# A change to a kernel

A Trainium2 kernel in raw Bass. Each change is traced through the code before it is run; then its result is given, and at the end why.

## The inputs

From the reference program:

~~~python
D_MODEL = 1024
BATCH = 1
SEQ = 256
DEPTH = 2
GRID_W = 64
CTX_LEN = 256
NORM_EPS = 1e-6
RW_HEAD_DIM = 64
RW_DIM = D_MODEL // 2
RW_HEADS = RW_DIM // RW_HEAD_DIM
RW_LORA_W = 32
RW_LORA_A = 32
RW_LORA_G = 96
RW_GN_EPS = 64e-5
RW_COLS = 3 * RW_DIM + 2 * RW_LORA_W + 2 * RW_LORA_A + RW_LORA_G
RW_SPLITS = (RW_DIM, 2 * RW_DIM, 3 * RW_DIM, 3 * RW_DIM + 2 * RW_LORA_W, 3 * RW_DIM + 2 * RW_LORA_W + 2 * RW_LORA_A)
MB_HEAD_DIM = 64
MB_DIM = D_MODEL // 2
MB_HEADS = MB_DIM // MB_HEAD_DIM
MB_GROUPS = 2
MB_STATE = 128
MB_CONV = 5
MB_CHUNK = 128
MB_XBC = MB_DIM + 2 * MB_GROUPS * MB_STATE
MB_COLS = MB_DIM + MB_XBC + 2 * MB_HEADS
MB_SPLITS = (MB_DIM, MB_DIM + MB_XBC)
MIX_IN = RW_COLS + MB_COLS
MIX_OUT = RW_DIM + MB_DIM
NA_HEAD_DIM = 64
NA_HEADS = D_MODEL // NA_HEAD_DIM
NA_KH = 8
NA_KW = 16
NA_QB = 16
NA_KB = 32
D_FF = 2816
N_EXPERTS = 8
TOP_K = 2
CONV_WIDTH = 3
D_CONV = 512
N_DIFF_HEADS = 4
DIFF_QK_DIM = 64
DIFF_V_DIM = 128
N_FOURIER_GROUPS = 8
def setup_inputs(seed=0):
    out = dict(first_inputs(seed))
    for name, value in second_inputs(seed + 1).items():
        if name != "x":
            out[name + "_2"] = value
    return out
def setup_inputs(seed=0):
    import zlib
    import numpy as np
    out = dict(_drawn_inputs(seed))
    spreads = {}
    factors = {'rw_w_up': 5.039,
     'rw_k_k': 2.896,
     'rw_k_a': 2.956,
     'rw_gn_w': 5.097,
     'rw_gn_b': 19.76,
     'mb_conv_b': 4.258,
     'mb_d': 4.603,
     'mb_norm_w': 2.811,
     'na_rpb': 27.257,
     'moe_router_b': 17.977,
     'ctx_2': 3.707,
     'ada_b_2': 5.807,
     'lambda_qk_2': 8.0,
     'subln_g_2': 8.0}
    for name, (base, spread) in spreads.items():
        noise = np.random.default_rng([zlib.crc32(name.encode()), seed]).standard_normal(out[name].shape)
        drawn = base * np.exp(spread * noise) if base else spread * noise
        out[name] = jnp.asarray(drawn.astype(out[name].dtype))
    for name, factor in factors.items():
        out[name] = (out[name] * factor).astype(out[name].dtype)
    return out
~~~

## The kernel

This version passes the check below. Parts that the changes do not touch are left out, as marked.

~~~python
import math
from contextlib import ExitStack
import numpy as np
import concourse.bass as bass
from concourse import mybir
F32 = mybir.dt.float32
ALU = mybir.AluOpType
ACT = mybir.ActivationFunctionType
AX = mybir.AxisListType
P = 128
D = 1024
KT = D // P
TC = 256
TL = 256
T = TC + TL
NCH = T // P
CTX, LAT = slice(0, TC), slice(TC, T)
# ... lines 18 to 50 left out
def pairs_of(g):
    return [n for n, group in enumerate(GROUP_OF) if group == g]
# ... lines 53 to 69 left out
CONSTS = [("ident", 128), ("mean", 128), ("head", 128), ("upper", 128), ("upper_in", 128),
# ... lines 71 to 73 left out
          ("first", 64), ("ones", 128), ("count", 128), ("heads", 128), ("one", 64)]
# ... lines 75 to 83 left out
def constants():
# ... lines 85 to 88 left out
    c["mean"] = np.full((P, P), 1.0 / D)
    c["ones"] = np.ones((P, P))
# ... lines 91 to 107 left out
    norm = 1 / math.sqrt(TL * P)
    c["dft_c"] = (norm * np.cos(ang)).reshape(2, P, TL).transpose(1, 0, 2).reshape(P, 512)
    c["dft_s"] = (-norm * np.sin(ang)).reshape(2, P, TL).transpose(1, 0, 2).reshape(P, 512)
    half = 16
# ... lines 112 to 173 left out
    def did(self, engine, *names):
        self.count[engine] = self.count.get(engine, 0) + 1
        for name in names:
            assert (engine, name) not in self.values, (engine, name)
            self.values[engine, name] = self.count[engine]
        return 1
    def at(self, engine, name):
        return 1 if self.known is None else self.known[engine, name]
# ... lines 182 to 188 left out
def build(nc, w, out, counts, stop="end"):
    did, at, now = counts.did, counts.at, counts.now
    PE, AC, VE, GP = "tensor", "scalar", "vector", "gpsimd"
    PEM, ACM, VEM = "tensor, experts", "scalar, experts", "vector, experts"
    slots, first = plan_slots(w)
    with ExitStack() as ctx:
        def sb(name, cols, *shape):
            t = ctx.enter_context(nc.sbuf_tensor(name, [P, cols], F32))
            return t[:, :]
        def sem(name):
            return ctx.enter_context(nc.semaphore(name))
# ... lines 200 to 211 left out
        hT, aT, mix = (cut(t, 0, KT, T) for t in (h_t, a_t, mix_t))
# ... lines 213 to 219 left out
        bank = [ctx.enter_context(nc.psum_tensor(f"bank{b}", [P, 512], F32))[:, :] for b in range(8)]
        def const(name, width=128):
            return consts[:, CO[name]:CO[name] + width]
# ... lines 223 to 234 left out
        pe_done, act_done, vec_done = sem("pe_done"), sem("act_done"), sem("vec_done")
# ... lines 236 to 241 left out
        block_info = ctx.enter_context(nc.sbuf_tensor("block_info", [1, 16], mybir.dt.int32))[:, :]
# ... lines 243 to 336 left out
        ac_ = cut(arena, 0, GROUPS_OF, 256)
        hid = cut(arena, 768, 2, GROUPS_OF, PART)
        gT = cut(arena, 2880, 2, GROUPS_OF, PART)
        yp, pgt = cut(arena, 5184, GROUPS_OF, 256), cut(arena, 5952, GROUPS_OF, 256)
        pm, pgw = cut(arena, 6720, 2, CAP), cut(arena, 6912, GROUPS_OF, 2, P)
        sgm = [cut(arena, 7680 + PART * i, PART) for i in range(2)]
        atok = cut(arena, 8384, 2, D)
        m_slots = [ring_t[:, MCOLS * i:MCOLS * i + MCOLS] for i in range(12)]
        m_slots += [arena[:, 13056 + MCOLS * i:13056 + MCOLS * i + MCOLS] for i in range(2)]
        UP_BANKS = ((0, 1, 2, 3, 4, 5), (6, 7, 0, 1, 2, 3))
        Y_BANKS = (6, 7, 5)
        lg, gates, ge, rank, chosen = (cut(small, 16 * i, 2, NE) for i in range(5))
        cmp_, cm2 = cut(small, 80, 2, NE, NE), cut(small, 208, 2, NE, NE)
        mx, sm = small[:, 336:338], small[:, 338:340]
        place = cut(small, 340, 2, NE)
        over, order = small[:, 356:372], small[:, 372:388]
        posb, gateb = cut(small, 388, 2, 14), cut(small, 416, 2, 14)
        which, w_pick, info = cut(small, 444, EXTRA, 16), cut(small, 524, EXTRA, 16), small[:, 604:620]
        place_past = cut(small, 620, 2, 2, NE)
        gb = cut(arena, 0, 4, TL)
        gc = cut(arena, 1024, 4, TL)
        vp = cut(arena, 2048, 4, TL + 2)
        q2, k2 = cut(arena, 3080, 4, TL), cut(arena, 4104, 4, T)
        v2 = cut(arena, 6152, NCH, 512)
        p2 = cut(arena, 8200, 2, 2, T)
        pt2 = cut(arena, 10248, 2, NCH, P)
        o2 = cut(arena, 11272, 8, P)
        DIFF_UNITS = [(hd, qt) for hd in range(4) for qt in range(2)]
        neg2, sum2, rec2 = (cut(small, 300 + 16 * i, 8, 2) for i in range(3))
        ratio2, ss2, scale2 = (small[:, 348 + 8 * i:356 + 8 * i] for i in range(3))
        rt = cut(arena, 12296, 2, TL)
        pd = cut(arena, 12808, 2, T)
        lamv = small[:, 0:8]
        lprod = cut(small, 16, 4, 64)
        G2 = cut(arena, 0, F2T, TL)
        fab = cut(arena, 0, 2, KT, 256)
        MODULATED = {0: (0, 0, 0), 1: (0, 0, 3), 2: (0, 1, 0), 3: (0, 1, 3), 5: (1, 0, 0),
                     7: (1, 0, 3), 9: (1, 1, 0), 11: (1, 1, 3), 13: (1, 0, 0)}
        GS = {0: 0, 1: 1, 2: 2, 3: 3, 5: 4, 7: 5, 9: 6, 11: 7, 13: 4}
        AFFINE = {6: 0, 8: 8, 10: 16, 12: 24}
        CENTRED = {st: hT if st == 13 else aT for st in (5, 6, 7, 8, 9, 10, 11, 12, 13)}
# ... lines 378 to 383 stand in the diff
        raw_row, wide_row = cut(arena, 8200, 5, TL), cut(arena, 14848, 2, TL)
        relu_row = cut(arena, 15360, 2, TL)
        weights_of = cut(arena, 13840, F2T, 4)
        moment = cut(arena, 14080, 2, KT, 32)
        token_row = cut(arena, 14592, TL)
        bias_c, bias_sq = arena[:, 14000:14008], arena[:, 14008:14016]
        bias_sum, bias_ms = arena[:, 14016:14017], arena[:, 14017:14018]
        tok = cut(arena, 14020, 10, 2)
        picks, token_sum = cut(arena, 14040, 3, 2), cut(arena, 14046, 2, 4)
        RAW_BANKS = (4, 5, 6, 7, 2, 3)
        R_, R2_, NRE_, A_, NAM_ = range(5)
        RESIDUALS = {6: "out2", 8: ("mlp", 0), 10: "fourier", 12: ("mlp", 1)}
        block = ctx.enter_context(nc.Block())
        @block.sync
        def _(sy):
            ada_src = w["w_ada"][0].rearrange("(k p) n -> p k n", p=P)
            sy.dma_start(cols, w["cols"]).then_inc(cols_in, 16)
            sy.dma_start(hT[:, :, CTX], w["ctxT"].rearrange("(k p) n -> p k n", p=P)).then_inc(h_in, 16)
            sy.dma_start(hT[:, :, LAT], w["xT"].rearrange("(k p) n -> p k n", p=P)).then_inc(h_in, 16)
            sy.dma_start(consts[:, 0:EARLY], w["consts"][:, 0:EARLY]).then_inc(consts_in, 16)
            for k in range(KT):
                sy.dma_start(ada_first[k], ada_src[:, k, 0:ADA_COLS]).then_inc(ada_in[k], 16)
            def ada_pair_in(u):
                if u:
                    sy.wait_ge(pe_done, at(PE, ("ada pair", u - 1)))
                else:
                    sy.wait_ge(vec_done, at(VE, ("norm", 0, KT - 1)))
                k, n0 = 2 * (u % 4), ADA_COLS * (1 + u // 4)
                sy.dma_start(ada_pair, ada_src[:, k:k + 2, n0:n0 + ADA_COLS]).then_inc(ada_more, 16)
            def load(s):
                old = s - RING
                if old < 0:
                    sy.wait_ge(pe_done, at(PE, ("ada", 3 if s < 2 else KT - 1)))
                else:
                    sy.wait_ge(pe_done, at(PE, ("slot", old)))
                sy.dma_start(slot(s), slots[s][2]).then_inc(w_full[s % RING], 16)
            def chunk_in(i):
                n, half = i // 2, i % 2
                b, layer = LATER[n // ADA]
                if i >= CHUNKS:
                    sy.wait_ge(vec_done, at(VE, ("chunk", i - CHUNKS)))
# ... lines 425 to 436 left out
            while s < len(slots):
# ... lines 438 to 458 left out
                if s == first["ffn"]:
                    sy.wait_ge(pe_done, at(PE, ("y", 15)))
                    for sl, name in ((CTX, "ctxT"), (LAT, "xT")):
                        sy.dma_start(hT[:, :, sl], w[name].rearrange("(k p) n -> p k n", p=P)
# ... lines 463 to 504 left out
                        expert = sy.value_load(block_info[0:1, bass.ds(e, 1)], min_val=0,
                                               max_val=NE - 1)
                        block_in(e, expert)
                    sy.wait_ge(pe_moe, blocks * per + per)
                load(s)
                if s == first["qkv"] + 11:
                    sy.wait_ge(vec_done, at(VE, ("norm", 2, KT - 1)))
                    sy.dma_start(hT[:, :, CTX], w["ctx2T"].rearrange("(k p) n -> p k n", p=P)
                                 ).then_inc(ctx2_in, 16)
                s += 1
            for k in range(0, KT, 2):
                sy.wait_ge(act_done, at(AC, ("norm", 12, k + 1, 1)))
                sy.dma_start(out.rearrange("(k p) n -> p k n", p=P)[:, k:k + 2, :], hT[:, k:k + 2, LAT]
                             ).then_inc(stored, 16)
            sy.wait_ge(stored, 4 * 16)
        @block.tensor
        def _(pe):
            mm = nc.tensor.matmul
            def full(s):
                pe.wait_ge(w_full[s % RING], filled(s))
                return slot(s)
            def add_tile(name, st, k, tile, b):
                i = mm(bank[b][:, 0:tile.shape[-1]], const("mean"), tile, start=(k == 0), stop=(k == KT - 1))
                if k == KT - 1:
                    i.then_inc(pe_done, did(PE, (name, st)))
            def square_in(st, sl, k):
                pe.wait_ge(act_done, at(AC, ("square", st, k)))
                add_tile("norm sum", st, k, SQUARES[st][:, k, sl], SUM_BANK[st])
            def two_in(name, st, acc, last, b):
                pe.wait_ge(pool_done, at(GP, (name, st)))
                n = acc.shape[-1]
                mm(bank[b][:, 0:n], const("mean"), acc, start=True, stop=False)
                if name == "norm sum":
                    pe.wait_ge(act_done, at(AC, ("square", st, KT - 1)))
                else:
                    pe.wait_ge(vec_done, at(VE, (RESIDUALS[st], KT - 1)))
                mm(bank[b][:, 0:n], const("mean"), last, start=False, stop=True
                   ).then_inc(pe_done, did(PE, (name, st)))
            def squares_two(st, sl):
                two_in("norm sum", st, SQUARES[st][:, 0, sl], SQUARES[st][:, KT - 1, sl], SUM_BANK[st])
            def residual_means(st):
                two_in("norm mean", st, partial, hT[:, KT - 1, LAT], 1)
# ... lines 547 to 552 stand in the diff
                    add_tile("norm mean", st, k, hT[:, k, LAT], 1)
            def keep_busy(n):
                for _ in range(n):
                    mm(bank[7][:, 0:256], ident, const("cs128", 256), start=True, stop=True,
                       skip_group_check=True)
            def normed(st, k):
                pe.wait_ge(act_done, at(AC, ("norm", st, k, 1)))
            def product(name, s0, n_slots, rhs, sl, banks, before, of=None, then=None):
                n = sl.stop - sl.start
                j = 0
                for s in range(s0, s0 + n_slots):
                    ws = full(s)
                    for t in range(2):
                        b = banks[j % len(banks)]
                        if j >= len(banks):
                            before(j - len(banks))
                        for k in range(KT):
                            if j == 0 and of is not None:
                                normed(of, k)
                            i = mm(bank[b][:, 0:n], ws[:, k, t * P:t * P + P], rhs[:, k, sl],
                                   start=(k == 0), stop=(k == KT - 1))
                        marks = [(name, j)] + ([("slot", s)] if t else [])
                        i.then_inc(pe_done, did(PE, *marks))
                        if then is not None and j:
                            then(j - 1)
                        j += 1
                if then is not None:
                    then(j - 1)
            def ada_tiles(k, ws, first_k, last_k):
                for t in range(4):
                    i = mm(bank[7][32 * t:32 * t + 2, :], csil[:, 0, k, :], ws[:, 512 * t:512 * t + 512],
                           start=first_k, stop=last_k, skip_group_check=True)
                return i
            def ada_turned(r):
                pe.wait_ge(act_done, at(AC, ("ada rows", r)))
                pick = ident[0:98, :].rearrange("p (t c) -> p t c", c=32)[:, :, 0:2]
                for q in range(4):
                    i = mm(bank[6][:, 8 * q:8 * q + 8], ada_rows[:, q * P:q * P + P], pick,
                           start=True, stop=True, skip_group_check=True)
                i.then_inc(pe_done, did(PE, ("ada turned", r)))
            def ada_pair_tiles(u):
# ... lines 594 to 601 left out
            squares_in(0, slice(0, T))
# ... lines 603 to 610 left out
            for c in range(NCH):
                for k in range(KT):
                    if c == 0:
                        normed(0, k)
# ... lines 615 to 826 left out
            def grown(name, u, p, by, i, halves=(0,)):
                t_ = half_of(TD, i, p, 0)
                for half in halves:
# ... lines 830 to 981 left out
            for j in range(FT):
                for i_, kind in enumerate(("ffn1", "ffn3")):
# ... lines 984 to 988 left out
                    for k in range(KT):
                        if j == 0 and i_ == 0:
                            normed(1, k)
# ... lines 992 to 1079 left out
            pe.wait_ge(pool_done, at(GP, ("norm mean", 13)))
            mm(bank[2][:, 0:TC], const("mean"), tmpB[:, CTX], start=True, stop=True
               ).then_inc(pe_done, did(PE, ("norm mean", 13)))
# ... lines 1083 to 1091 left out
            mm(bank[7][:, 0:8], const("ones"), const("count", 8), start=True, stop=True
# ... lines 1093 to 1095 left out
            for c in range(2):
                for k in range(KT):
                    if c == 0:
                        normed(3, k)
# ... lines 1100 to 1113 left out
            mm(bank[6][:, 8:16], const("ones"), chosen[:, 0, :], start=False, stop=True,
               skip_group_check=True)
            for c in range(2):
                i = mm(bank[6][:, 16:24], const("ones"), chosen[:, c, :], start=(c == 0),
# ... lines 1118 to 1173 left out
                        if k < KT - 1:
                            i.then_inc(pe_moe, mark(PEM, ("up", p, k)))
                for n, (p, c) in enumerate(DOWN):
                    ws = landed(32 + n)
                    for g in range(GROUPS_OF):
                        if n == 0 and g == 0:
                            of_vec(("gT", 0, 2))
                            of_vec(("hid", 1, 0))
                        if c == 0 and p == 1:
                            of_vec(("gT", 1, g))
                        for q in range(4):
                            i = mm(bank[Y_BANKS[g]][32 * q:32 * q + 32, 0:256],
                                   gT[:, p, g, 32 * c:32 * c + 32],
                                   ws[:, 256 * q:256 * q + 256], start=(n == 0),
                                   stop=(n == len(DOWN) - 1), skip_group_check=True)
                    i.then_inc(pe_moe, mark(PEM, ("down", n)))
                    if n == 7:
                        of_vec(("hid", 1, 2))
                        of_act_last(("y", 2))
                        outputs_back().then_inc(pe_moe, mark(PEM, "back"))
                    if n == 14:
                        of_vec(("h", KT - 1))
                        of_vec("Pg")
                        for g in range(GROUPS_OF):
                            for c in range(2):
                                i = nc.tensor.transpose(bank[1 + g // 2][:, 256 * (g % 2) + c * P:
                                                                         256 * (g % 2) + c * P + P],
                                                        pgw[:, g, c, :], ident)
                        i.then_inc(pe_moe, mark(PEM, "gates turned"))
                    if n == 16:
                        of_vec("P")
                        gather().then_inc(pe_moe, mark(PEM, "gather"))
            def marked(engine, *names):
                return 1
            for e in range(NE - 1):
                expert_block(e, marked)
            pe.wait_ge(vec_done, at(VE, "blocks"))
            blocks = pe.value_load(block_info[0:1, 13:14], min_val=NE, max_val=NE + EXTRA)
            with pe.Fori(NE - 1, blocks) as e:
                expert_block(e, did)
            counts.values[PEM, ("per", "moe")] = counts.count[PEM] - per
# ... lines 1215 to 1221 stand in the diff
                for k in range(KT):
                    i = mm(bank[6 + j // 2][:, o:o + 256], ws[:, k, j % 2 * P:j % 2 * P + P], aT[:, k, CTX],
# ... lines 1224 to 1245 stand in the diff
                    pe.wait_ge(vec_done, at(VE, ("rope", n - 2)))
                pe.wait_ge(act_done, at(AC, ("k2", n) if n < 4 else ("in2", n + 4)))
                mm(bank[6 + n % 2][:, 0:TL], const("turn"), src, start=True, stop=True
                   ).then_inc(pe_done, did(PE, ("turn", n)))
            for j in range(4):
                s = first["kv2"] + j // 2
                ws = full(s)
                if j >= 2:
                    pe.wait_ge(act_done, at(AC, ("k2", j - 2)))
                for k in range(KT):
                    if j == 0:
                        normed(5, k)
                    i = mm(bank[2 + j % 2][:, 0:TL], ws[:, k, j % 2 * P:j % 2 * P + P], aT[:, k, LAT],
                           start=(k == 0), stop=(k == KT - 1))
                i.then_inc(pe_done, did(PE, ("k2", j), *([("slot", s)] if j % 2 else [])))
            for n in range(4):
                half, c = n // 2, 2 + n % 2
                s = first["kv2"] + 2 + half
                ws = full(s)
                pe.wait_ge(act_done, at(AC, ("v2 ctx", n) if n < 2 else ("v2", n - 2)))
                for k in range(KT):
                    i = mm(bank[5 - n % 2][:, 0:256], aT[:, k, c * P:c * P + P], ws[:, k, :],
                           start=(k == 0), stop=(k == KT - 1))
                i.then_inc(pe_done, did(PE, ("v2", n), *([("slot", s)] if c == 3 else [])))
                turn(n)
            pe.wait_ge(act_done, at(AC, ("k2", 3)))
            product("in2", first["in2"], 8, aT, LAT, [2, 3],
                    lambda j: pe.wait_ge(act_done, at(AC, ("in2", j))),
                    then=lambda j: turn(j - 4) if 8 <= j < 12 else None)
            pe.wait_ge(act_done, at(AC, ("in2", 15)))
            pe.wait_ge(vec_done, at(VE, ("rope", 7)))
            def scores2(w_):
                hd, qt = DIFF_UNITS[w_]
                for cp in range(2):
                    hp = slice(64 * cp, 64 * cp + 64)
                    if w_ >= 2:
                        pe.wait_ge(act_done, at(AC, ("exp2", w_ - 2, cp)))
                    i = mm(bank[2 * (w_ % 2) + cp], q2[hp, hd, qt * P:qt * P + P], k2[hp, hd, :],
                           start=True, stop=True)
                i.then_inc(pe_done, did(PE, ("s2", w_)))
            def weights_turned2(w_):
# ... lines 1287 to 1290 left out
            def values2(w_):
# ... lines 1292 to 1296 left out
                for m in range(NCH):
                    i = mm(bank[6 + w_ % 2][:, o:o + P], pt2[:, w_ % 2, m, :], v2[:, m, hd * P:hd * P + P],
# ... lines 1299 to 1315 left out
            def outwards(name, s0, st, rhs):
                mm(bank[1][:, 0:KT], const("mean"), col("ln_b_2", AFFINE[st], KT), start=True, stop=True
                   ).then_inc(pe_done, did(PE, ("bias mean", st)))
                def bias_square(j):
                    if j == 1:
                        pe.wait_ge(vec_done, at(VE, ("bias sq", st)))
                        mm(bank[1][:, KT:2 * KT], const("mean"), bias_sq, start=True, stop=True
# ... lines 1323 to 1337 left out
            def token_sums(post):
                for part, of in enumerate((lambda k: centred[:, k, :], lambda k: mix[:, k, LAT])):
                    for k in range(KT):
                        if part:
                            pe.wait_ge(act_done, at(AC, ("square", post, k)))
# ... lines 1343 to 1364 left out
            def mlp(i, st):
# ... lines 1366 to 1390 left out
                squares_in(st + 1, LAT)
# ... lines 1392 to 1394 left out
            mean_after(9, 8)
            squares_in(9, LAT)
            keep_busy(7)
            n = 0
            for c in range(2):
                for g in range(0, KT, 2):
                    if n >= 2:
                        pe.wait_ge(act_done, at(AC, ("fab", n - 2)))
                    for m in range(2):
                        if c == 0:
                            normed(9, g + m)
                        i = mm(bank[2 + n % 2][:, 256 * m:256 * m + 256],
                               aT[:, g + m, TC + c * P:TC + c * P + P], const("cs128", 256),
                               start=True, stop=True, skip_group_check=True)
                    i.then_inc(pe_done, did(PE, ("fab", n)))
                    n += 1
            pe.wait_ge(act_done, at(AC, ("fab", 7)))
            dft = (cut(const("dft_c", 512), 0, 2, TL), cut(const("dft_s", 512), 0, 2, TL))
            for g in range(KT):
                if g >= 2:
                    pe.wait_ge(act_done, at(AC, ("fm", g - 2)))
                for c in range(2):
                    for part in range(2):
                        i = mm(bank[4 + g % 2][:, 0:TL], fab[:, c, g, part * P:part * P + P],
                               dft[part][:, c, :], start=(c + part == 0), stop=(c + part == 2))
                i.then_inc(pe_done, did(PE, ("fm", g)))
            pe.wait_ge(act_done, at(AC, ("fm", KT - 1)))
            outwards("fourier", first["fourier"], 10, mix)
            mlp(1, 11)
        @block.scalar
        def _(ac):
            act = nc.scalar.activation
            def square(st, sl, k):
                src = CENTRED[st] if st in CENTRED else hT
                act(SQUARES[st][:, k, sl], src[:, k, sl], ACT.Square
                    ).then_inc(act_done, did(AC, ("square", st, k)))
            def squares_after(st, sl, name):
                for k in range(KT):
                    ac.wait_ge(vec_done, at(VE, (name, k)))
                    square(st, sl, k)
            def root(st, sl):
                n = sl.stop - sl.start
                ac.wait_ge(vec_done, at(VE, ("var", st)))
                act(tmpB[:, 0:n], tmpA[:, 0:n], ACT.Sqrt).then_inc(act_done, did(AC, ("sqrt", st)))
            def centred_squares(st, sl):
# ... lines 1440 to 1445 stand in the diff
                    ac.wait_ge(pe_done, at(PE, ("ada", KT - 1)))
                    ada_rows_out(0)
                    ac.wait_ge(vec_done, at(VE, ("gs", 0)))
                apply(st, sl)
            def apply(st, sl):
                for k in range(KT):
                    ac.wait_ge(vec_done, at(VE, ("norm", st, k)))
                    for s in range(2):
                        if SEQS[s].start < sl.start or SEQS[s].stop > sl.stop:
                            continue
                        dst, bias = aT, 0.0
                        if st in MODULATED:
                            scale, bias = gs[:, GS[st], k, s:s + 1], mod(*MODULATED[st], k, s)
                        elif st in AFFINE:
                            dst = hT
                            scale = col("ln_g_2", AFFINE[st] + k)
                            bias = col("ln_b_2", AFFINE[st] + k)
                        else:
                            dst, scale = hT, col("norm_final", k)
                        src = hT if st == 13 else aT
                        act(dst[:, k, SEQS[s]], src[:, k, SEQS[s]], ACT.Identity, bias=bias,
                            scale=scale).then_inc(act_done, did(AC, ("norm", st, k, s)))
            def copy(name, dst, src, scale=1.0):
                act(dst, src, ACT.Copy, scale=scale).then_inc(act_done, did(AC, name))
            def ada_rows_out(r):
                copy(("ada rows", r), ada_rows, bank[7][0:98, :])
            ac.wait_ge(cols_in, 16)
            for i, name in enumerate(("c_ctx", "c", "c_ctx_2", "c_2")):
                act(csil[:, i // 2, :, i % 2], col(name, 0, 8), ACT.Silu
                    ).then_inc(act_done, did(AC, ("cond", i)))
            ac.wait_ge(h_in, 2 * 16)
            for k in range(KT):
                square(0, slice(0, T), k)
            norm(0, slice(0, T))
            ac.wait_ge(pe_done, at(PE, ("zg", 0)))
            for c in range(NCH):
                act(zg[:, c, 0:256], bank[2 + c][:, 0:256], ACT.Silu).then_inc(act_done, did(AC, ("zg", 0, c)))
            for c in range(NCH):
                ac.wait_ge(pe_done, at(PE, ("zg dt", c)))
                ac.wait_ge(vec_done, at(VE, "dt_raw" if c == NCH - 1 else ("dt_raw", c)))
                act(zg[:, c, 256:512], bank[DT_BANKS[c]][:, 0:256], ACT.Silu
                    ).then_inc(act_done, did(AC, ("zg", 1, c)))
            ac.wait_ge(vec_done, at(VE, "xpad edges"))
            def xbc_copy(j):
                ac.wait_ge(pe_done, at(PE, ("xbc", j)))
                copy(("xbc", j), xpad[:, j, :, 2:TC + 2],
# ... lines 1492 to 1567 left out
            for c in range(NCH):
                ac.wait_ge(pe_done, at(PE, ("vt", c)))
                copy(("vt", c), vt[:, c, :], bank[LATE_BANKS[1][c]])
            for j in range(4):
                ac.wait_ge(pe_done, at(PE, ("gate", j)))
                copy(("gate", j), gate[:, j, :], bank[LATE_BANKS[0][j]])
# ... lines 1574 to 1582 left out
            def out_of(name, u, b, dst):
                ac.wait_ge(pe_done, at(PE, (name, u)))
                copy((name, u), dst, cut(bank[b], 0, 4, P))
            def power_out(name, u, i):
                for p in range(2):
                    ac.wait_ge(pe_done, at(PE, (name, u, p)))
                    copy((name, u, p), ED[i][:, p, 0:256], bank[POWER_BANK[p]][:, 0:256])
            def bridge_out(u, lv):
                for p in range(2):
                    ac.wait_ge(pe_done, at(PE, ("Z", u, lv, p)))
                    copy(("Z", u, lv, p), zt[:, 2 * p:2 * p + 2, :], cut(bank[POWER_BANK[p]], 0, 2, P))
# ... lines 1594 to 1596 left out
            for u in range(len(UNITS)):
# ... lines 1598 to 1606 left out
                copy(("xs", u), xs, cut(bank[0], 0, 2, P))
# ... lines 1608 to 1610 left out
                copy(("us", u), us, cut(bank[0], 0, 2, P))
# ... lines 1612 to 1619 left out
            def first_parts(ns):
                for n in ns:
# ... lines 1622 to 1624 left out
                    for s in range(2):
                        copy(("first part", n, s), sums[n % SUMS][:, s, :], chunk[2 * n % CHUNKS][:, 0, :],
                             csil[:, LATER[n // ADA][0], 0, s:s + 1])
            for k in range(KT):
                ac.wait_ge(vec_done, at(VE, ("mix res", k)))
                square(1, slice(0, T), k)
# ... lines 1631 to 1634 left out
            def later_rows_out(g):
                if g in LAYER_AT:
# ... lines 1637 to 1640 left out
                    copy(("later rows", of), later_rows, bank[ROWS_BANK])
# ... lines 1642 to 1648 left out
            for k in range(KT):
                later_rows_out(FT + k)
                ac.wait_ge(vec_done, at(VE, ("ffn res", k)))
                square(2, slice(0, T), k)
# ... lines 1653 to 1656 left out
            for j in range(KT):
                ac.wait_ge(pe_done, at(PE, ("q1", j)))
                copy(("q1", j), q1[:, j, :], bank[1 + j % 2][:, 0:TL], HD ** -0.5)
            for j in range(KT):
                ac.wait_ge(pe_done, at(PE, ("k1", j)))
                copy(("k1", j), k1[:, j, :], bank[1 + j % 2])
            for n in range(16):
                ac.wait_ge(pe_done, at(PE, ("v1", n)))
                copy(("v1", n), v1[:, n % 4, 256 * (n // 4):256 * (n // 4) + 256],
# ... lines 1666 to 1672 left out
            for u in range(len(NA_UNITS)):
                if u + 1 < len(NA_UNITS):
                    weights(u + 1)
                for q in range(2):
                    ac.wait_ge(pe_done, at(PE, ("pt1", u, q)))
                    copy(("pt1", u, q), pt[u % 2][q], cut(bank[4 + q], 0, NCH, P))
            for k in range(KT):
                ac.wait_ge(vec_done, at(VE, ("centre", 13, k)))
                square(13, CTX, k)
            for k in range(KT):
                if k == 5:
                    root(13, CTX)
                ac.wait_ge(vec_done, at(VE, ("na res", k)))
                square(3, LAT, k)
            norm(3, LAT)
            ac.wait_ge(vec_done, at(VE, "lg max"))
            act(small[:, 32:48], small[:, 32:48], ACT.Exp).then_inc(act_done, did(AC, "ge"))
            for n in range(4):
                ac.wait_ge(pe_done, at(PE, ("atok", n)))
                copy(("atok", n), atok[:, n // 2, 512 * (n % 2):512 * (n % 2) + 512], bank[2 + n])
            apply(13, CTX)
            per = at(ACM, ("per", "moe"))
            pper, vper = at(PEM, ("per", "moe")), at(VEM, ("per", "moe"))
            ac.wait_ge(act_done, now(AC))
            counts.count[ACM] = per
            act(small[:, 700:701], ident[:, 0:1], ACT.Copy).then_inc(ac_moe, per)
            ac.wait_ge(vec_done, at(VE, "blocks"))
            blocks = ac.value_load(block_info[0:1, 13:14], min_val=NE, max_val=NE + EXTRA)
            with ac.Fori(0, blocks) as e:
                def of_pe(name):
                    ac.wait_ge(pe_moe, e * pper + at(PEM, name))
                for p in range(2):
                    for g in range(GROUPS_OF):
                        n = GROUPS_OF * p + g
                        of_pe(("gu", p, g))
                        if n >= 2:
                            ac.wait_ge(ve_moe, e * vper + at(VEM, ("hid", (n - 2) // 3, (n - 2) % 3)))
                        act(sgm[n % 2], bank[UP_BANKS[p][2 * g]][:, 0:PART], ACT.Silu
                            ).then_inc(ac_moe, did(ACM, ("sg", p, g)))
                of_pe("gates turned")
                act(pgt[:, 0:2, :], cut(bank[1], 0, 2, 256), ACT.Copy).then_inc(ac_moe, did(ACM, "gates 0"))
                act(pgt[:, 2, :], bank[2][:, 0:256], ACT.Copy).then_inc(ac_moe, did(ACM, "gates"))
                of_pe(("down", len(DOWN) - 1))
                for g in range(GROUPS_OF):
# ... lines 1717 to 1724 stand in the diff
                copy(("k2 ctx", h), k2[:, 2 * h:2 * h + 2, CTX], cut(bank[6 + h], 0, 2, 256))
            for c in range(2):
                ac.wait_ge(pe_done, at(PE, ("v2 ctx", c)))
                copy(("v2 ctx", c), v2[:, c, :], bank[5 - c])
            for j in range(4):
                ac.wait_ge(pe_done, at(PE, ("k2", j)))
                copy(("k2", j), k2[:, j, LAT], bank[2 + j % 2][:, 0:TL])
            for n in range(4):
                ac.wait_ge(pe_done, at(PE, ("v2", n)))
                copy(("v2", n), v2[:, 2 + n % 2, 256 * (n // 2):256 * (n // 2) + 256],
                     bank[5 - n % 2][:, 0:256])
            ac.wait_ge(vec_done, at(VE, "vp edge 1"))
            for j in range(16):
                ac.wait_ge(pe_done, at(PE, ("in2", j)))
                src = bank[2 + j % 2][:, 0:TL]
                if j < 4:
                    copy(("in2", j), gc[:, j, :], src)
                elif j < 8:
                    copy(("in2", j), vp[:, j - 4, 1:TL + 1], src)
                elif j < 12:
                    copy(("in2", j), q2[:, j - 8, :], src, HD ** -0.5)
                else:
                    copy(("in2", j), gb[:, j - 12, :], src)
            ac.wait_ge(vec_done, at(VE, "lam sums"))
            act(lamv[:, 2:4], lamv[:, 0:2], ACT.Exp).then_inc(act_done, did(AC, "lam"))
            def weights2(w_):
                for cp in range(2):
                    ac.wait_ge(vec_done, at(VE, ("m2", w_, cp)))
                    act(p2[:, w_ % 2, cp, :], bank[2 * (w_ % 2) + cp], ACT.Exp, bias=neg2[:, w_, cp:cp + 1],
                        accum_out=sum2[:, w_, cp:cp + 1]).then_inc(act_done, did(AC, ("exp2", w_, cp)))
            def square2(w_):
                ac.wait_ge(pe_done, at(PE, ("o2", w_)))
                act(rt[:, w_ % 2, 0:P], bank[6 + w_ % 2][:, P * (w_ // 2):P * (w_ // 2) + P], ACT.Square,
                    accum_out=ss2[:, w_:w_ + 1]).then_inc(act_done, did(AC, ("o2 sq", w_)))
            weights2(0)
            for w_ in range(len(DIFF_UNITS)):
                if w_ + 1 < len(DIFF_UNITS):
                    weights2(w_ + 1)
                ac.wait_ge(pe_done, at(PE, ("pt2", w_)))
                copy(("pt2", w_), pt2[:, w_ % 2, :, :], cut(bank[4 + w_ % 2], 0, NCH, P))
                if w_ >= 1:
# ... lines 1766 to 1770 left out
            copy("o_attn 0", mix[:, 4:8, TC:TC + P], cut(bank[0], 0, 4, P), col("subln_g_2", 0))
            def mlp(i, st):
                post = st - 1
                for k in range(KT):
                    ac.wait_ge(vec_done, at(VE, ("centre", post, k)))
                    act(mix[:, k, LAT], centred[:, k, :], ACT.Square
                        ).then_inc(act_done, did(AC, ("square", post, k)))
                ac.wait_ge(pe_done, at(PE, ("token sums", post)))
                copy(("token row", post), token_row, bank[0][:, 0:TL])
# ... lines 1780 to 1784 left out
                copy(("row", R2_, post), raw_row[:, R2_, :], bank[0][:, TL:T])
                copy(("row", R_, post), raw_row[:, R_, :], bank[0][:, 0:TL])
                copy(("row", NRE_, post), raw_row[:, NRE_, :], bank[1][:, TL:T])
                def hidden(j):
                    ac.wait_ge(vec_done, at(VE, ("raw sum", i, j)))
# ... lines 1790 to 1794 left out
                for j in range(F2T):
                    ac.wait_ge(pe_done, at(PE, (("mlp1", i), j)))
                    copy(("raw weights", i, j), weights_of[:, j, :], bank[RAW_BANKS[j % len(RAW_BANKS)]][:, TL:TL + 4])
                    if j:
                        hidden(j - 1)
                    if 10 <= j < 10 + KT:
                        k = j - 10
                        ac.wait_ge(pool_done, at(GP, ("residual", post, k)))
                        act(hT[:, k, LAT], hT[:, k, LAT], ACT.Identity, bias=col("ln_b_2", AFFINE[post] + k),
# ... lines 1804 to 1810 left out
            for n in range(8):
                ac.wait_ge(pe_done, at(PE, ("fab", n)))
                copy(("fab", n), fab[:, n // 4, 2 * (n % 4):2 * (n % 4) + 2, :],
                     bank[2 + n % 2].rearrange("p (a b) -> p a b", a=2))
            for g in range(KT):
                ac.wait_ge(pe_done, at(PE, ("fm", g)))
                copy(("fm", g), mix[:, g, LAT], bank[4 + g % 2][:, 0:TL])
# ... lines 1818 to 1821 left out
        def _(gp):
# ... lines 1823 to 1837 left out
            def sum_of(name, st, dst, tile, arrived, n=KT - 1):
                for k in range(1, n):
                    if k == 1:
                        arrived(0)
                    else:
                        gp.wait_ge(pool_done, at(GP, (name, st, k - 1)))
                    arrived(k)
                    G.tensor_tensor(dst, dst if k > 1 else tile(0), tile(k), ALU.add
                                    ).then_inc(pool_done, did(GP, (name, st) if k == n - 1 else (name, st, k)))
            def sum_of_squares(st, sl):
                sum_of("norm sum", st, SQUARES[st][:, 0, sl], lambda k: SQUARES[st][:, k, sl],
                       lambda k: gp.wait_ge(act_done, at(AC, ("square", st, k))))
            def sum_of_residuals(st):
                sum_of("norm mean", st, partial, lambda k: hT[:, k, LAT],
# ... lines 1852 to 1854 left out
            sum_of("norm mean", 13, tmpB[:, CTX], lambda k: hT[:, k, CTX], lambda k: gp.wait_ge(ctx2_in, 16), KT)
            sum_of_squares(13, CTX)
            sum_of_squares(3, LAT)
            def residual_normed(post):
                gp.wait_ge(act_done, at(AC, ("row", R_, post)))
                for k in range(KT):
                    G.tensor_tensor(hT[:, k, LAT], centred[:, k, :], raw_row[:, R_, :], ALU.mult
# ... lines 1862 to 1867 left out
        def _(ve):
# ... lines 1869 to 1871 left out
            def centre(st, sl):
                n = sl.stop - sl.start
                ve.wait_ge(pe_done, at(PE, ("norm mean", st)))
                for k in range(KT):
                    V.tensor_tensor(CENTRED[st][:, k, sl], hT[:, k, sl], bank[2 if st == 13 else 1][:, 0:n],
                                    ALU.subtract).then_inc(vec_done, did(VE, ("centre", st, k)))
            def variance(st, sl):
                n = sl.stop - sl.start
                ve.wait_ge(pe_done, at(PE, ("norm sum", st)))
                V.tensor_scalar(tmpA[:, 0:n], bank[SUM_BANK[st]][:, 0:n],
                                LN_EPS if st in CENTRED else RMS_EPS, None, ALU.add
                                ).then_inc(vec_done, did(VE, ("var", st)))
            def scaled(st, sl):
# ... lines 1885 to 1888 left out
                src = CENTRED[st] if st in CENTRED else hT
                dst = hT if st == 13 else aT
# ... lines 1891 to 1901 left out
            def residual(name, j, src, gate, seqs):
                for s in seqs:
                    part = src[:, SEQS[s]] if len(seqs) == 2 else src
                    V.scalar_tensor_tensor(hT[:, j, SEQS[s]], part, mod(*gate, j, s), hT[:, j, SEQS[s]],
                                           ALU.mult, ALU.add
                                           ).then_inc(vec_done, did(VE, (name, j) if s else (name, j, "ctx")))
# ... lines 1908 to 1968 left out
            op("mu sum", V.tensor_tensor(mu0, col("mu_prev", 0, 13), col("mu_next", 0, 13), ALU.add))
            op("mu0", V.tensor_scalar(mu0, mu0, -1.0, 1.0, ALU.mult, ALU.add))
            op("1 - k_a", V.tensor_scalar(less_ka, col("rw_k_a", 0, 4), -1.0, 1.0, ALU.mult, ALU.add))
            op("mug sum", V.tensor_tensor(mu0g[0:96, :], mug[0:96, 0:1], mug[0:96, 1:2], ALU.add))
# ... lines 1973 to 2080 left out
                        op(("st", u), V.tensor_tensor(cut(st_m, 0, 8, HD), cut(st_m, 0, 8, HD),
                                                      wide(etot[:, :, None], 8, HD), ALU.mult))
# ... lines 2083 to 2235 left out
            for u, (d, c, pg) in enumerate(UNITS):
# ... lines 2237 to 2277 left out
                op(("s sum", u), V.tensor_tensor(stt_, sin_[u % 2], cut(bank[6], 0, 2, P), ALU.add))
# ... lines 2279 to 2296 left out
            op("yr sum", V.tensor_reduce(m_, yh, AX.X, ALU.add))
            op("yr mean", V.tensor_scalar(m_, m_, 1.0 / HD, None, ALU.mult))
# ... lines 2299 to 2395 left out
            op("gate sum", V.tensor_reduce(sm, gates, AX.X, ALU.add))
            op("gate 1/sum", V.reciprocal(mx, sm))
# ... lines 2398 to 2451 left out
            op("over sum", V.tensor_reduce(info[:, 13:14], over, AX.X, ALU.add))
# ... lines 2453 to 2455 left out
            def back_added(f, inc, counter, name):
                V.scalar_tensor_tensor(hT[:, f, LAT], bank[f // 2][:, 256 * (f % 2):256 * (f % 2) + 256],
                                       mod(0, 1, 5, f, 1), hT[:, f, LAT], ALU.mult, ALU.add
# ... lines 2459 to 2567 left out
            def add_scaled(name, j, src, gate):
                op((name, j, "gated"), V.tensor_scalar(tmpA[:, 0:TL], src, mod(*gate, j, 1), None, ALU.mult))
                op((name, j), V.scalar_tensor_tensor(hT[:, j, LAT], hT[:, j, LAT], ALPHA, tmpA[:, 0:TL],
                                                     ALU.mult, ALU.add))
            def raw_constants(post):
# ... lines 2573 to 2577 left out
                ve.wait_ge(pe_done, at(PE, ("bias mean", post)))
                op(("bias sum", post), V.tensor_reduce(bias_sum, bank[1][:, 0:KT], AX.X, ALU.add))
# ... lines 2580 to 2591 left out
            def outwards(name, post, gate):
                raw_constants(post)
                for j in range(KT):
                    ve.wait_ge(pe_done, at(PE, (name, j)))
                    add_scaled(name, j, bank[2 + j % 2][:, 0:TL], gate)
                    V.tensor_scalar(raw[:, j, 0:TL], hT[:, j, LAT], raw[:, j, TL:TL + 1], None, ALU.mult
# ... lines 2598 to 2601 left out
            def token_moments(post):
# ... lines 2603 to 2607 left out
                op(("token sum", post), V.tensor_reduce(
# ... lines 2609 to 2623 left out
            def mlp(i, st):
                post = st - 1
                ve.wait_ge(pe_done, at(PE, ("norm mean", post)))
                for k in range(KT):
                    V.tensor_tensor(centred[:, k, :], hT[:, k, LAT], bank[1][:, 0:TL], ALU.subtract
# ... lines 2629 to 2635 left out
                for j in range(F2T):
# ... lines 2637 to 2642 left out
                    for q, part in ((NAM_, 0), (R2_, 1), (NRE_, 2)):
                        op(("raw sum", i, j) if part == 2 else ("raw part", i, j, part),
# ... lines 2645 to 2672 left out
def bias_by_query(rpb):
    cols_ = np.clip(np.arange(GRID_W)[None, :] - np.arange(GRID_W)[:, None] + NA_KW - 1,
                    0, 2 * NA_KW - 2)
    halves = [rpb[:, 5 - half:11 - half][:, :, cols_].transpose(2, 0, 1, 3) for half in range(2)]
    return np.ascontiguousarray(np.concatenate(halves, axis=0).reshape(P, -1))
# ... lines 2678 to 2689 left out
def kernel(**inputs):
# ... lines 2691 to 2695 left out
    arrays["ctxT"] = np.ascontiguousarray(inputs["ctx"][0].T)
# ... lines 2697 to 2706 left out
~~~

## The check

Each version is built for the chip and then run in the instruction-level simulator with its race detector on. The run must end, and the outputs must be finite and agree with the reference within bounds. A version can fail by a data race, a semaphore race, a deadlock, NaN or inf, wrong values, a read of memory that it has not written, or a refusal by the build. The simulator fills memory that was never written with NaN and refuses most reads of bytes that still belong to an earlier tile.

## Change 1, to the kernel above

~~~diff
--- before.py
+++ after.py
@@ -378,6 +378,7 @@
         SQUARES = {st: aT if st in (0, 1, 2, 4) else mix for st in range(14)}
         SUM_BANK = {st: {4: 4, 13: 3}.get(st, 0) for st in range(14)}
         partial = tmpB[:, TL:T]
+        GROUP_BANK = {("norm sum", 4): 4, ("norm mean", 5): 4, ("norm sum", 5): 0}
         RAW = {7: 0, 11: 1}
         raw = a_t.rearrange("p (k t) -> p k t", k=KT)[:, :, 0:TL + 4]
         centred = hT[:, :, CTX]
@@ -547,6 +548,16 @@
             def squares_in(st, sl):
                 for k in range(KT):
                     square_in(st, sl, k)
+            def grouped(name, st, tile, arrived):
+                for k in range(KT):
+                    arrived(k)
+                    i = mm(bank[GROUP_BANK[name, st]][32 * (k % 4):32 * (k % 4) + 32, 0:TL], const("ones", 32), tile(k),
+                           start=(k < 4), stop=(k >= 4), skip_group_check=True)
+                i.then_inc(pe_done, did(PE, ("group", name, st)))
+            def groups_added(name, st, b):
+                pe.wait_ge(act_done, at(AC, ("group", name, st)))
+                mm(bank[b][:, 0:TL], const("mean"), partial, start=True, stop=True
+                   ).then_inc(pe_done, did(PE, (name, st)))
             def mean_after(st, before_st):
                 for k in range(KT):
                     pe.wait_ge(act_done, at(AC, ("norm", before_st, k, 1)))
@@ -1215,7 +1226,10 @@
             pe.wait_ge(ac_moe, blocks * aper + aper)
             pe.wait_ge(ve_moe, blocks * vper + vper)
             outputs_back().then_inc(pe_done, did(PE, "back last"))
-            squares_in(4, LAT)
+            def squares_grouped(st):
+                grouped("norm sum", st, lambda k: SQUARES[st][:, k, LAT],
+                        lambda k: pe.wait_ge(act_done, at(AC, ("square", st, k))))
+            squares_grouped(4)
             def context_keys(j):
                 ws = full(first["kv2"] + j // 2)
                 o = 256 * (j % 2)
@@ -1224,22 +1238,27 @@
                            start=(k == 0), stop=(k == KT - 1), skip_group_check=True)
                 if j % 2:
                     i.then_inc(pe_done, did(PE, ("k2 ctx", j // 2)))
-            def context_values(c):
-                for half in range(2):
+            def context_values(c, halves=(0, 1)):
+                for half in halves:
                     ws = full(first["kv2"] + 2 + half)
                     for k in range(KT):
                         i = mm(bank[5 - c][:, 256 * half:256 * half + 256], aT[:, k, c * P:c * P + P],
                                ws[:, k, :], start=(k == 0), stop=(k == KT - 1), skip_group_check=True)
-                i.then_inc(pe_done, did(PE, ("v2 ctx", c)))
+                if half:
+                    i.then_inc(pe_done, did(PE, ("v2 ctx", c)))
             pe.wait_ge(act_done, at(AC, ("norm", 13, KT - 1, 0)))
             context_keys(0)
+            groups_added("norm sum", 4, SUM_BANK[4])
             context_keys(1)
-            mean_after(5, 4)
             context_keys(2)
-            squares_in(5, LAT)
+            grouped("norm mean", 5, lambda k: hT[:, k, LAT], lambda k: normed(4, k))
             context_keys(3)
+            groups_added("norm mean", 5, 1)
             context_values(0)
-            context_values(1)
+            squares_grouped(5)
+            context_values(1, (0,))
+            groups_added("norm sum", 5, SUM_BANK[5])
+            context_values(1, (1,))
             def turn(n):
                 src = k2[:, n, LAT] if n < 4 else q2[:, n - 4, :]
                 if n >= 2:
@@ -1440,6 +1459,9 @@
                 for k in range(KT):
                     ac.wait_ge(vec_done, at(VE, ("centre", st, k)))
                     square(st, sl, k)
+            def group_out(name, st):
+                ac.wait_ge(pe_done, at(PE, ("group", name, st)))
+                copy(("group", name, st), partial, bank[GROUP_BANK[name, st]][:, 0:TL], 1.0 / 32)
             def norm(st, sl):
                 root(st, sl)
                 if st == 0:
@@ -1717,8 +1739,11 @@
                     act(yp[:, g, :], bank[Y_BANKS[g]][:, 0:256], ACT.Copy).then_inc(ac_moe, did(ACM, ("y", g)))
             counts.values[ACM, ("per", "moe")] = counts.count[ACM] - per
             squares_after(4, LAT, "moe res")
+            group_out("norm sum", 4)
             norm(4, LAT)
+            group_out("norm mean", 5)
             centred_squares(5, LAT)
+            group_out("norm sum", 5)
             norm(5, LAT)
             for h in range(2):
                 ac.wait_ge(pe_done, at(PE, ("k2 ctx", h)))
~~~

### Trace

1. Hunks in order.
   - Setup: `GROUP_BANK` maps ("norm sum", 4) to bank 4, ("norm mean", 5) to bank 4 and ("norm sum", 5) to bank 0.
   - PE helpers: `grouped` makes eight matmuls into 32-partition strips of one bank. `groups_added` makes one matmul of `partial` (tmpB columns 256:512).
   - PE after the experts: `squares_in(4, LAT)` becomes `squares_grouped(4)`.
   - PE: `context_values` takes `halves`. The order of context_keys, context_values and the sums changes, and `mean_after(5, 4)` and `squares_in(5, LAT)` go.
   - ACT helper: `group_out` copies a bank to `partial`, scaled by 1/32.
   - ACT sequence: three `group_out` calls surround norm 4 and norm 5.

2. Arithmetic of `grouped`. For k=0 the output is partitions 0:32, start true. k=3 writes 96:128, start true. k=4 returns to 0:32 with start false and stop true, and k=7 ends in 96:128. `const("ones", 32)` is [128, 32], so every row of strip t holds the column sum of tiles t and t+4. After the 1/32 copy, the `mean` matmul (entries 1/1024) sums 128 rows: 32 rows × 1/32 × four strips × 1/1024. The result is the total over 1024 features divided by 1024, as before.

3. Does start on k=1 erase the partial sum of k=0? The Trainium skill's PSUM page says that the first flag clears bits over the bank times the quadrants written. Each strip is exactly one quadrant, so the k=4 matmul finds its bits set by k=0 and adds. All use full K=128 rows, so they are different column tiles, not different row tiles. The expert down matmuls already interleave strips `32 * q` in one bank in this pattern.

4. Operand legality. The stationary operand is 128 by 32 fp32 in SBUF, the moving one 128 by 256 fp32, and the output strips start at 0, 32, 64 and 96. ACT reads PSUM fp32 and writes SBUF fp32, and `copy` already takes a scale. The `ones` constant was used by PE before this point.

5. Bank 4 at the first group. Earlier readers are expert evacuations; PE has passed `pe.wait_ge(ac_moe, blocks * aper + aper)` and the `ve_moe` wait. `outputs_back` is read from `bank[f // 2]`, banks 0 to 3. Bank 4 is free. PE waits ("square", 4, k) for each k, increments ("group", "norm sum", 4) on k=7, then runs context_keys(0) in bank 6.

6. First handover. ACT waits that mark, copies bank 4 to `partial`, and increments ("group", "norm sum", 4) on act_done. PE waits exactly that in `groups_added`, then overwrites bank 4 with start true. VE `variance` waits ("norm sum", 4) on PE and reads `bank[SUM_BANK[4]]`, which is 4. PE meanwhile writes bank 6 or 7 only. No overlap in bank 4.

7. Does the second group overwrite bank 4 before VE has read it? `normed(4, k)` waits ("norm", 4, k, 1) on ACT, each behind VE ("norm", 4, k), while ACT's root is behind VE ("var", 4). The read is complete first. The hT[:, k, LAT] tile read is the one that ACT wrote: stage 4 is in neither `MODULATED` nor `AFFINE`, so dst is hT.

8. Reuse of `partial`. ACT's second copy waits PE ("group", "norm mean", 5), behind the matmul ("norm sum", 4) that read `partial`. Matmuls complete in program order and pe_done is cumulative, so the reader is finished. The third copy waits ("group", "norm sum", 5), after the ("norm mean", 5) matmul. Both write-after-read cases close.

9. Other users of tmpB columns 256:512. `root` writes 0:n with n=256 for LAT and CTX, and the stage 13 sum on GP uses `tmpB[:, CTX]`, columns 0:256. The full-width norms (stages 0 to 2) are far earlier. GP's `partial` sums serve `RESIDUALS` stages 6, 8, 10 and 12; stage 6 needs out2 results, which descend from norm 5. VE bodies in the left-out lines, such as rope, are not visible and could not be checked for tmpB.

10. Banks for the stage 5 mean. `groups_added("norm mean", 5, 1)` writes bank 1 after waiting ACT's copy of bank 4. Bank 1's earlier readers were the residual additions feeding "moe res", before the stage 4 squares. VE `centre(5)` waits ("norm mean", 5) and reads bank 1, as before.

11. Stage 5 squares. ACT squares into mix LAT after each VE centre; PE waits ("square", 5, k) and writes bank 0. Its old contents, residual rows f=0 and 1, were consumed before "moe res". ACT copies bank 0, PE waits, and rewrites bank 0 for VE's `variance(5)`. The next printed bank 0 writers come after norm 5.

12. `context_values(1, (0,))` writes bank 4 columns 0:256. Is ACT still copying the mean groups? `groups_added("norm mean", 5, 1)` already waited that copy, earlier on PE. The second half starts at column 256: its first flag clears bits in the bank but not data, and the first half is already complete, so its sums stay.

13. Marks. With halves (0,) the final `half` is 0 and no increment occurs; with (1,) it is 1 and ("v2 ctx", 1) is made once. context_values(0) uses the default and ends with half=1. The old names ("norm sum", 4), ("norm mean", 5) and ("norm sum", 5) are each made once. The new tuples are distinct, so the duplicate assertion in `did` is not met.

14. Deadlock check. ACT order: squares 4, copy A, norm 4, copy B, squares 5, copy C, norm 5, then context copies. PE order: group A, keys 0, add A, keys 1 and 2, group B, keys 3, add B, values 0, group C, half value, add C, half value. PE never waits a context copy inside this stretch; keys use separate columns of banks 6 and 7, values use 5 and 4. The chain advances alternately.

15. Weight slots: values 0 now runs before group C and needs slots kv2+2 and kv2+3. `load` waits on older slot marks. No kv2 slot is freed in this stretch in either version, so all four must fit together already. The print has `sy.wait_ge(pe_moe, blocks * per + per)` before `load(s)`; any other special wait for those loads would be in left-out sync lines.

16. Removed waits: `mean_after` waited ("norm", 4, k, 1), kept by `normed(4, k)`; the per-square waits are kept in both `squares_grouped` calls. VE's later writes to aT LAT still follow the PE sums over the stage 4 squares, through ("norm sum", 4).

17. Weighing. No printed line gives a fault. The riskiest new access is the repeated ACT write of `partial`, closed by `ac.wait_ge(pe_done, at(PE, ("group", name, st)))`, which stands behind the previous reader on PE. The remaining doubt is in hidden tmpB users and hidden load waits. The forecast is that the version passes.

Verdict before the run: it passes the check (chance of passing: 88 in 100).

### Result

The version passed the check. It also gave the right result on a Trainium2 chip.

## Why change 1 passed

A near version failed with a data race:

~~~text
PsumBankConflict: PSUM bank conflict (core 0): PE WRITE(bank0) and the earlier DVE READ(bank0) both use PSUM bank 0, partitions 0-31, and nothing orders them: the earlier instruction is DVE instruction #2572 and engine PE is only synchronized with DVE instructions through #2571.
[cut]
~~~

From that version to this one:

~~~diff
--- before.py
+++ after.py
@@ -379,4 +379,5 @@
         SUM_BANK = {st: {4: 4, 13: 3}.get(st, 0) for st in range(14)}
         partial = tmpB[:, TL:T]
+        GROUP_BANK = {("norm sum", 4): 4, ("norm mean", 5): 4, ("norm sum", 5): 0}
         RAW = {7: 0, 11: 1}
         raw = a_t.rearrange("p (k t) -> p k t", k=KT)[:, :, 0:TL + 4]
@@ -551,5 +552,5 @@
                 for k in range(KT):
                     arrived(k)
-                    i = mm(bank[0][32 * (k % 4):32 * (k % 4) + 32, 0:TL], const("ones", 32), tile(k),
+                    i = mm(bank[GROUP_BANK[name, st]][32 * (k % 4):32 * (k % 4) + 32, 0:TL], const("ones", 32), tile(k),
                            start=(k < 4), stop=(k >= 4), skip_group_check=True)
                 i.then_inc(pe_done, did(PE, ("group", name, st)))
@@ -1461,5 +1462,5 @@
             def group_out(name, st):
                 ac.wait_ge(pe_done, at(PE, ("group", name, st)))
-                copy(("group", name, st), partial, bank[0][:, 0:TL], 1.0 / 32)
+                copy(("group", name, st), partial, bank[GROUP_BANK[name, st]][:, 0:TL], 1.0 / 32)
             def norm(st, sl):
                 root(st, sl)
~~~

The delicate place is the first stage-4 strip. `squares_after(4, LAT, "moe res")` makes ACT wait per k, and PE waits per k for that square. So the k=0 matmul is ordered only behind the first residual row. `back_added` reads `bank[f // 2]`, so rows f=0 and f=1 both lie in bank 0. The entry `("norm sum", 4): 4` moves the strips to bank 4, whose expert readers PE has passed at `pe.wait_ge(ac_moe, blocks * aper + aper)` and the `ve_moe` wait.

The near version used `bank[0]` for every group. Its message gives a PE write at partitions 0-31, the k=0 strip, against DVE instruction #2572, with PE synchronized through #2571. Likely #2571 is row f=0 and #2572 row f=1; the message does not name them. The rule comes from the PSUM skill page and the message: two engines on one bank and quadrant must be ordered.

Bank 0 stays safe for `("norm sum", 5)`. Its k=0 square follows `("centre", 5, 0)`, which waits the stage-5 mean, built from all eight `normed(4, k)` waits and so behind every residual row. Bank 4's reuse for the mean is behind `("var", 4)`.

The trace in hindsight. The forecast was right. Step 5 decided it: residual rows come from banks 0 to 3, while the first group uses bank 4 after the expert waits. It did not ask what bank 0 would have done there.

Step 10 is false in "before the stage 4 squares": square k waits only for its own `("moe res", k)`, so square 0 can precede the bank 1 reads of f=2 and 3. Those reads are ordered before the bank 1 write by `normed(4, k)`. That per-row order is what broke the near version.

Steps 9 and 15 rested on left-out lines. The pass found no conflict over tmpB and no stuck load on the simulated run. Step 17 ranked `partial` first; the near run shows the bank choice was the tighter place.

To carry over. When PSUM sums start on a per-tile wait, check that the first wait covers every earlier read of that whole bank and quadrant by another engine, since one bank may hold several tiles' rows.
